# A change to a kernel

A Trainium2 kernel in raw Bass. Each change is traced through the code before it is run; then its result is given, and at the end why.

## The inputs

From the reference program:

~~~python
D_MODEL = 1024
BATCH = 1
SEQ = 128
DEPTH = 2
DEC_BATCH = 1
DEC_SEQ = 512
PAST_LEN = 128
GRID_W = 64
N_BRANCH = 4
BR_W = 512
H_A = 4
DK_A = 128
DV_A = 128
CHUNK = 64
CONV_K = 3
HY_BANDS = 16
HY_EMB = 1 + 2 * HY_BANDS
HY_FF = 64
H_C = 4
DH_C = 128
WIN_R = 8
WIN_C = 16
H_D = 4
DQK_D = 64
DV_D = 128
Q_BLOCK = 128
ROPE_BASE = 10000.0
EPS = 1e-6
N_A = 4 * BR_W + 4 * H_A
N_B = 4 * BR_W
N_C = 4 * BR_W
N_D = 4 * BR_W
N_IN = N_A + N_B + N_C + N_D
kernel_name = 'hybrid_prefix_diffusion_trunk_step'
~~~

The reference program's inputs, by name, type and shape:

~~~text
x_prompt: float32 [1, 128, 1024]
x_sample: float32 [1, 512, 1024]
state_gdn: float32 [1, 2, 2, 4, 128, 128]
cache_nat_kv: float32 [1, 2, 2, 4, 128, 128]
cache_diff_kv: float32 [1, 2, 2, 4, 128, 128]
c: float32 [1, 1024]
c_ctx: float32 [1024]
w_mod: float32 [2, 1024, 3072]
b_mod: float32 [2, 3072]
g_pre: float32 [2, 1024]
g_post: float32 [2, 1024]
w_in: float32 [2, 1024, 8208]
gdn_conv: float32 [2, 3, 1536]
gdn_a_log: float32 [2, 2, 4]
gdn_dt_bias: float32 [2, 2, 4]
gdn_norm: float32 [2, 128]
hy_conv: float32 [2, 3, 1536]
hy_w1: float32 [2, 33, 64]
hy_b1: float32 [2, 64]
hy_w2: float32 [2, 64, 64]
hy_b2: float32 [2, 64]
hy_w3: float32 [2, 64, 1024]
hy_b3: float32 [2, 1024]
hy_decay: float32 [2, 1024]
hy_skip: float32 [2, 2, 512]
nat_rpb: float32 [2, 4, 15, 31]
diff_lam: float32 [2, 4, 64]
diff_norm: float32 [2, 128]
w_branch: float32 [2, 4, 512, 1024]
w_merge: float32 [2, 1024, 4096]
b_merge: float32 [2, 4096]
w_out: float32 [2, 1024, 1024]
~~~

## The kernel

This version passes the check below. Parts that the changes do not touch are left out, as marked.

~~~python
import concourse.bass as bass
from concourse import mybir
from contextlib import ExitStack
import math
import numpy as np
DEPTH, D, NT, SAMPLE, PROMPT = 2, 1024, 640, 512, 128
TILES, KT, HEADS, W = 5, 8, 4, 128
GRID_W, WIN_R, WIN_C = 64, 8, 16
BANDS, HY_EMB, HY_FF = 16, 33, 64
EPS = 1e-6
LEVELS = 7
SP1 = NT + 1
# ... lines 13 to 18 stand in the diff
SPLIT_BLOCKS = 4 * BRANCH_BLOCKS + OUT_BLOCKS
RAW_BLOCKS = MOD_BLOCKS + SPLIT_BLOCKS
# ... lines 21 to 24 left out
def program(nc, I, O):
# ... lines 26 to 28 left out
    with ctx:
        def sb(name, shape, dt=f32):
            return ctx.enter_context(nc.sbuf_tensor(name, [shape[0], int(np.prod(shape[1:]))], dt))
        def view(t, *dims, at=0):
            n = int(np.prod(dims))
            names = "abcd"[:len(dims)]
            return t[:, at:at + n].rearrange(
                "p (" + " ".join(names) + ") -> p " + " ".join(names),
# ... lines 37 to 44 stand in the diff
        y_hi, y_lo = view(y_hi_t, HEADS, NT), view(y_lo_t, HEADS, NT)
        merged_t = sb("merged", [128, KT, NT])
        merged = view(merged_t, KT, NT)
        tmp640 = sb("tmp640", [128, NT])
        ident, ones = sb("ident", [128, 128]), sb("ones", [128, 128])
        tri_t, strict_t = sb("tri", [128, 2, 128]), sb("strict", [128, 2, 128])
        tri, strict = view(tri_t, 2, 128), view(strict_t, 2, 128)
        level_t, level_now = sb("level", [128, LEVELS, 384], u8), sb("level_now", [128, 384], u8)
        level, level_v = view(level_t, LEVELS, 384), view(level_now, 3, 128)
        swap = sb("swap", [128, 128])
        dist = sb("dist", [128, TILES])
        neg_half = sb("neg_half", [128, 16])
        small_t = sb("small", [128, DEPTH * HEADS, NSMALL])
        small = view(small_t, DEPTH * HEADS, NSMALL)
        vecs_t = sb("vecs", [128, DEPTH, NVEC])
        vecs = view(vecs_t, DEPTH, NVEC)
        cond_raw, cond = sb("cond_raw", [128, KT * 2]), sb("cond", [128, KT * 2])
# ... lines 62 to 69 left out
        ab_s = sb("ab_s", [128, 10, 40])
# ... lines 71 to 88 left out
        psum_a = [ctx.enter_context(nc.psum_tensor(f"proj{i}", [128, 1024], f32)) for i in range(2)]
        M = ctx.enter_context(nc.psum_tensor("mix", [128, 2048], f32))
        passed = {n: ctx.enter_context(nc.semaphore(f"passed_{n}")) for n in ("SP", "Pool", "PE", "Activation", "DVE")}
        class Signal:
            all = []
            def __init__(self, name, per_layer, first=0, step=1):
                self.sem = ctx.enter_context(nc.semaphore(name))
                self.per, self.step = per_layer, step
                self.first = max(first, 1) if step == 1 else 0
                Signal.all.append(self)
            def at(self, layer, n):
                return layer * (self.per * self.step) + n * self.step + self.first
        def held(eng):
# ... lines 102 to 114 stand in the diff
        rope_in = [Signal(f"rope_in{i}", 1, step=16) for i in range(2)]
        consts_in = Signal("consts_in", 0, step=16)
# ... lines 117 to 119 left out
        mod_row, mod_t = Signal("mod_row", MOD_BLOCKS // 4), Signal("mod_t", 1)
# ... lines 121 to 125 left out
        xt_mm = Signal("xt_mm", KT)
        ht_raw = Signal("ht_raw", KT)
        h_ready = Signal("h_ready", KT)
# ... lines 129 to 131 left out
        gc_mm = Signal("gc_mm", 1)
# ... lines 133 to 136 left out
        hid_mm = Signal("hid_mm", 2)
        hid_arg = Signal("hid_arg", 2)
        hid_sin = Signal("hid_sin", 2)
# ... lines 140 to 161 left out
                      ("s", "mx", "p", "pn", "pt_mm", "pt"))
        Dd = attention("D", ("in0", "in1", "kv0", "kv1"), ("tr", "vt", "rope", "ss", "rn", "on", "ot", "y", "stored"),
# ... lines 164 to 170 stand in the diff
        x_back = Signal("x_back", 1, step=16)
        x_reload = Signal("x_reload", 1, step=16)
# ... lines 173 to 176 left out
        feat = pre.take(NT)[0:HY_EMB]
        hy_w12 = pre.take(2 * HY_FF)[0:HY_FF]
        hid_tmp = pre.take(2, NT)[0:HY_FF]
# ... lines 180 to 182 left out
        gate_b = end.take(2, D)
        y_cm = end.take(2, NT)
        diag = end.take(16, 128)
# ... lines 186 to 218 left out
        t1, t2 = view(tmp640, 4, 128), view(gate_sg_t, 4, 128)
# ... lines 220 to 228 left out
        d_o = c_.take(TILES, 128)
        d_sq = c_.take(NT)
        cosT, sinT = c_.take(512), c_.take(512)
        rope_tmp = c_.take(512)
# ... lines 233 to 244 stand in the diff
            eng.wait_ge(started, 1)
        block = ctx.enter_context(nc.Block())
        @block.sync
        def _(sp):
            for s in Signal.all:
                if s.per and s.first:
# ... lines 251 to 257 stand in the diff
                sp.wait_ge(hi_ready.sem, hi_ready.at(layer, 0))
# ... lines 259 to 270 stand in the diff
                    held(sp)
                    sp.wait_ge(lo_ready.sem, lo_ready.at(layer, n - RING + 1))
                    held(sp)
                    load(static % RING, src)
                for b in range(4):
                    with sp.Fori(0, HEADS) as h:
                        for s in range(UNIT):
                            stream(h * UNIT + (base(b) + s), s, I["w_in"][layer, b, h * UNIT + s, :, :])
                    with sp.Fori(0, 2) as i:
                        for s in range(6):
                            stream(i * 6 + (base(b) + HEADS * UNIT + s), s, I["w_mb"][layer, b, i * 6 + s, :, :])
                with sp.Fori(0, OUT_BLOCKS // RING) as i:
                    for s in range(RING):
                        stream(i * RING + (base(4) + s), s, I["w_out"][layer, i * RING + s, :, :])
        @block.gpsimd
        def _(pool):
            P = nc.gpsimd
            start(pool)
            for dst, src in ((ident, I["ident"]), (ones, I["ones"]), (tri_t, I["tri"]), (strict_t, I["strict"]),
# ... lines 290 to 297 stand in the diff
            pool.dma_start(O["x"][SAMPLE:NT, :], I["x_prompt"]).then_inc(x_out.sem, 16)
# ... lines 299 to 304 stand in the diff
                P.tensor_tensor(stat[:, 0:cols], stat[:, 0:cols], neg_half[:, 0:cols], ALU.pow).then_inc(done_sig.sem, done_sig.step)
            with pool.Fori(0, DEPTH) as layer:
                if True:
                    pool.dma_start(lam_in[:, :], I["lam"][layer, :, :].to_broadcast([128, 256])).then_inc(layer_in2[0].sem, layer_in2[0].step)
                    pool.dma_start(ab_w[:, :], I["ab_w"][layer, :, :]).then_inc(layer_in2[1].sem, layer_in2[1].step)
                    pool.dma_start(hy_w12[0:HY_FF, :], I["w12"][layer, :, :]).then_inc(layer_in2[2].sem, layer_in2[2].step)
                    pool.dma_start(feat[:, :], I["feat"]).then_inc(layer_in2[3].sem, layer_in2[3].step)
                power(layer, x_sq, 1, x_rn, 5)
                pool.wait_ge(h_ready.sem, h_ready.at(layer, KT))
                held(pool)
                pool.wait_ge(hid_sin.sem, hid_sin.at(layer, 2))
                held(pool)
                P.memset(pad, 0.0).then_inc(pad_zero.sem, pad_zero.step)
                with pool.Fori(0, HEADS) as h:
                    it = layer * HEADS + h
                    if True:
                        pool.wait_ge(A_su.sem, A_su.at(layer, h * 5))
                        held(pool)
                        pool.dma_start(S, I["state"][layer, h, :, :].rearrange("p (a b) -> p a b", a=2)).then_inc(A_s_in.sem, A_s_in.step)
# ... lines 324 to 336 left out
                    P.drain().then_inc(A_stored.sem, A_stored.step)
                pool.wait_ge(A_y.sem, A_y.at(layer, HEADS))
                held(pool)
                for i, (dst, src) in enumerate(((F_s, "F_s"), (F_p, "F_p"), (Fi_s, "Fi_s"), (Fi_p, "Fi_p"))):
                    pool.dma_start(dst, I[src].rearrange("p (a b) -> p a b", b=dst.shape[-1]) if len(dst.shape) == 3
                                                 else I[src].rearrange("p (a b c) -> p a b c", b=6, c=128)).then_inc(B_const[i].sem, B_const[i].step)
                pool.dma_start(w3[0:65], I["w3"][layer, :, :].rearrange("p (a b) -> p a b", a=4)).then_inc(layer_in2[4].sem, layer_in2[4].step)
                pool.dma_start(dec_abs, I["decay"][layer, :, :].rearrange("o (a b) -> o a b", a=4).to_broadcast([128, 4, 256])).then_inc(layer_in2[5].sem, layer_in2[5].step)
                pool.wait_ge(B_y.sem, B_y.at(layer, HEADS))
                held(pool)
                with pool.Fori(0, HEADS) as h:
                    pool.wait_ge(C["y"].sem, C["y"].at(layer, h))
                    held(pool)
                    pool.dma_start(ctx_k, I["nat_kT"][layer, h, :, :]).then_inc(C["in0"].sem, C["in0"].step)
                    pool.dma_start(ctx_v, I["nat_v"][layer, h, :, :]).then_inc(C["in1"].sem, C["in1"].step)
                    pool.dma_start(bias, I["bias"][layer, h, :, :]).then_inc(C["in2"].sem, C["in2"].step)
# ... lines 353 to 360 left out
                    P.drain().then_inc(C["stored"].sem, C["stored"].step)
                pool.wait_ge(C["y"].sem, C["y"].at(layer, HEADS))
                held(pool)
                pool.dma_start(cosT, I["cos"]).then_inc(rope_in[0].sem, rope_in[0].step)
                pool.dma_start(sinT, I["sin"]).then_inc(rope_in[1].sem, rope_in[1].step)
                with pool.Fori(0, HEADS) as h:
                    pool.wait_ge(Dd["y"].sem, Dd["y"].at(layer, h))
                    held(pool)
                    pool.dma_start(ctx_k, I["diff_kT"][layer, h, :, :]).then_inc(Dd["in0"].sem, Dd["in0"].step)
                    pool.dma_start(ctx_v, I["diff_v"][layer, h, :, :]).then_inc(Dd["in1"].sem, Dd["in1"].step)
# ... lines 371 to 378 left out
                    P.drain().then_inc(Dd["stored"].sem, Dd["stored"].step)
# ... lines 380 to 390 left out
        def _(pe):
# ... lines 392 to 394 left out
            def mm(out, l, r, start=True, stop=True):
                return T.matmul(out, l, r, start=start, stop=stop)
# ... lines 397 to 407 left out
            def project(layer, n, p, static, pstatic, parts=None):
                pe.wait_ge(hi_ready.sem, hi_ready.at(layer, n + 1))
                pe.wait_ge(lo_ready.sem, lo_ready.at(layer, n + 1))
                pe.wait_ge(proj_taken.sem, proj_taken.at(layer, p - 1))
                args = (static, h_hi_v, h_lo_v, KT, 0, psum_a[pstatic % 2])
                if parts is None:
                    product(*args).then_inc(block_done.sem, block_done.step)
                    return None
                def piece(i):
                    last = product(*args, part=range(i * KT // parts, (i + 1) * KT // parts))
                    if i == parts - 1:
                        last.then_inc(block_done.sem, block_done.step)
                return piece
            with pe.Fori(0, DEPTH) as layer:
                if True:
                    pe.wait_ge(cond_ready.sem, 1)
                    pe.wait_ge(ytm.sem, ytm.at(layer, 0))
                    held(pe)
# ... lines 426 to 435 stand in the diff
                                last = mm(M[:, bass.ds(i * 16 + (1536 + 8 * g + 2 * s), 2)], gate_sg[0:2, g, 128 * s:128 * s + 128], ident[0:2, 0:2])
                    pe.drain().then_inc(mod_t.sem, mod_t.step)
# ... lines 438 to 441 left out
                for k in range(KT):
                    at = 1024 * (k % 2)
                    if k >= 2:
                        pe.wait_ge(ht_raw.sem, ht_raw.at(layer, k - 1))
# ... lines 446 to 462 stand in the diff
                    for j, (w, x) in enumerate(((ab_w_hi, h_hi_v), (ab_w_hi, h_lo_v), (ab_w_lo, h_hi_v))):
                        a, z = k == 0 and j == 0, k == KT - 1 and j == 2
# ... lines 465 to 479 stand in the diff
                held(pe)
                with pe.Fori(0, HEADS) as h:
# ... lines 482 to 547 left out
                    piece = unit(0, h, 5, 4)
# ... lines 549 to 573 left out
                def merge(b, y_sig):
                    pe.wait_ge(y_sig.sem, y_sig.at(layer, HEADS))
                    held(pe)
                    def pair(i, q, ahead=True):
# ... lines 578 to 582 left out
                        for s in range(2):
                            pe.wait_ge(merged_step.sem, merged_step.at(layer, step + s - 1))
                            last = product(q, y_hi, y_lo, HEADS, HEADS * s, M[:, 1024 * s:1024 * s + NT])
                            last.then_inc(*((br_mm.sem, br_mm.step) if s == 0 else (block_done.sem, block_done.step)))
# ... lines 587 to 610 left out
                with pe.Fori(0, HEADS) as h:
                    pe.wait_ge(B_y.sem, B_y.at(layer, h))
                    pe.wait_ge(merged_step.sem, merged_step.at(layer, 8))
# ... lines 614 to 621 left out
                    for r in range(2):
                        if r == 0:
                            pe.wait_ge(B_conv.sem, B_conv.at(layer, h * 3 + 1))
                            src = [B_c[:, 0, x:x + 128] for x in CONV_TILE]
                        else:
                            pe.wait_ge(B_z1.sem, B_z1.at(layer, h + 1))
                            src = [z1[:, 128 * t:128 * t + 128] for t in range(TILES)]
# ... lines 629 to 641 left out
                with pe.Fori(0, HEADS) as h:
                    unit(2, h, 2)
                    pe.wait_ge(C["y"].sem, C["y"].at(layer, h))
                    pe.wait_ge(merged_step.sem, merged_step.at(layer, 16))
                    pe.wait_ge(proj_taken.sem, proj_taken.at(layer, h * UNIT + (pbase(2) + 3)))
                    for t in range(TILES):
                        tr(M[:, 1024 + 128 * t:1152 + 128 * t], vT[:, 128 * t:128 * t + 128])
                    tr(M[:, 1664:1792], kT[:, SAMPLE:NT]).then_inc(C["tr"].sem, C["tr"].step)
                    for i in range(3):
                        pe.wait_ge(C[f"in{i}"].sem, C[f"in{i}"].at(layer, h + 1))
                    def scores(m):
# ... lines 653 to 658 left out
                        else:
                            mm(M[:, 512:640], q, kT[:, SAMPLE:NT]).then_inc(C["s"].sem, C["s"].step)
# ... lines 661 to 680 left out
                with pe.Fori(0, HEADS) as h:
                    unit(3, h, 2)
                    pe.wait_ge(Dd["y"].sem, Dd["y"].at(layer, h))
                    pe.wait_ge(merged_step.sem, merged_step.at(layer, 24))
                    pe.wait_ge(proj_taken.sem, proj_taken.at(layer, h * UNIT + (pbase(3) + 3)))
# ... lines 686 to 689 left out
                    tr(M[:, 1664:1792], kT[:, SAMPLE:NT]).then_inc(Dd["tr"].sem, Dd["tr"].step)
# ... lines 691 to 693 left out
                    pe.wait_ge(proj_taken.sem, proj_taken.at(layer, h * UNIT + (pbase(3) + 4)))
# ... lines 695 to 707 left out
                    piece = unit(3, h, 4, 4)
                    for m in range(5):
# ... lines 710 to 715 left out
                        first = 0 if m < 4 else 4
                        for t in range(first, TILES):
# ... lines 718 to 720 left out
                        for t in range(first, TILES):
                            v = ctx_v if (t == 4 and m < 4) else v_t[:, t, :]
                            last = mm(M[:, NT:NT + 128], PT[:, t, 0:128], v, t == first, t == 4)
# ... lines 724 to 729 left out
                    last.then_inc(Dd["ot"].sem, Dd["ot"].step)
                merge(3, Dd["y"])
# ... lines 732 to 738 stand in the diff
                        last = tr(M[:, 1024 * (n % 2) + 128 * t:1024 * (n % 2) + 128 * t + 128],
# ... lines 740 to 750 stand in the diff
                        back(n - 1)
                back(OUT_BLOCKS - 1)
        @block.scalar
        def _(act):
# ... lines 755 to 761 stand in the diff
            def split_hi(layer, n, static):
                r, s = static % RING, static % SPLITS
                act.wait_ge(raw_in[r].sem, raw_in[r].at(layer, raw_uses(n, static)))
                act.wait_ge(block_done.sem, block_done.at(layer, n - SPLITS + 1))
                copy(w_hi[:, s, :, :], raw[:, r, :, :]).then_inc(hi_ready.sem, hi_ready.step)
            def taken(instruction):
                instruction.then_inc(proj_taken.sem, proj_taken.step)
            act.wait_ge(x_in.sem, 2 * x_in.step)
            with act.Fori(0, DEPTH) as layer:
                def rows(g):
                    act.wait_ge(mod_mm.sem, mod_mm.at(layer, 4 * g + 4))
                    copy(gate_sg[0:2, g % 2, 0:512], M[0:2, 512 * (g % 2):512 * (g % 2) + 512]).then_inc(mod_row.sem, mod_row.step)
# ... lines 774 to 778 left out
                last.then_inc(x_ss.sem, x_ss.step)
                for g in range(3, MOD_BLOCKS // 4):
# ... lines 781 to 788 stand in the diff
                    act.wait_ge(xt_mm.sem, xt_mm.at(layer, k + 1))
                    if k >= 2:
                        act.wait_ge(h_ready.sem, h_ready.at(layer, k - 1))
                    A.activation(gate_sg[:, k % 2, 0:SAMPLE], M[:, at:at + SAMPLE], ACT.Identity,
# ... lines 793 to 803 stand in the diff
                A.activation(exp_alog[:, :], vecs[:, layer, V_ALOG:V_ALOG + 8], ACT.Exp)
# ... lines 805 to 814 stand in the diff
                    copy(pad[:, 1:1 + SAMPLE], p[:, 0:SAMPLE])
                    taken(copy(pad[:, 2 + SAMPLE:2 + NT], p[:, SAMPLE:NT]))
                def unit_hi(b, h, j):
                    split_hi(layer, h * UNIT + (base(b) + j), j)
                def head_block(b, h, j):
                    if j >= 2:
                        unit_hi(b, h, j + 2)
                    act.wait_ge(block_done.sem, block_done.at(layer, h * UNIT + (base(b) + j + 1)))
                    return psum_a[j % 2]
                with act.Fori(0, HEADS) as h:
# ... lines 825 to 833 left out
                    copy(A_tmv[:, :, 4, :], M[:, 1536:1920].rearrange("p (w c) -> p w c", w=3)).then_inc(A_tm.sem, A_tm.step)
# ... lines 835 to 839 left out
                    copy(kqT, M[:, 0:1280].rearrange("p (t j c) -> p t j c", t=5, j=2)).then_inc(A_kqt.sem, A_kqt.step)
# ... lines 841 to 843 left out
                    for d, t in groups:
                        copy(Qn[:, d, t, :], dec[:, d, t, :], -1.0).then_inc(A_qn.sem, A_qn.step)
                    with act.Fori(1, LEVELS) as lv:
                        for gi, (d, t) in enumerate(groups):
                            act.wait_ge(A_q.sem, A_q.at(layer, h * (3 * (LEVELS - 1)) + lv * 3 + (gi - 2)))
                            src = M[:, 512 * gi:512 * gi + (512 if gi < 2 else 256)].rearrange("p (d t c) -> p d t c", c=128, d=1 if gi < 2 else 2)
                            copy(Qn[:, d, t, :], src, -1.0).then_inc(A_qn.sem, A_qn.step)
                    act.wait_ge(A_wt_mm.sem, A_wt_mm.at(layer, h + 1))
                    copy(Qn[:, :, 0:4, :], M[:, 0:1024].rearrange("p (d t c) -> p d t c", d=2, t=4), -1.0).then_inc(A_wt.sem, A_wt.step)
                    for n in range(5):
                        act.wait_ge(A_va.sem, A_va.at(layer, h * 5 + (n + 1)))
                        copy(vn, M[:, 1024:1280].rearrange("p (d c) -> p d c", d=2)).then_inc(A_vn.sem, A_vn.step)
                    unit_hi(0, h, 7)
                def merge(b):
                    def pair(i, q, ahead=True):
                        n = i * 6 + (base(b) + HEADS * UNIT + 3 * q)
                        step = i * 4 + (8 * b + 2 * q)
                        for s in range(2):
                            act.wait_ge(block_done.sem, block_done.at(layer, n + s + 1))
                            act.wait_ge(merged_step.sem, merged_step.at(layer, step + s - 1))
# ... lines 864 to 878 left out
                with act.Fori(0, HEADS) as h:
# ... lines 880 to 886 left out
                    copy(Hf, M[:, 0:2048].rearrange("p (f o c) -> p f o c", f=8, o=2)).then_inc(B_h.sem, B_h.step)
                    p = head_block(1, h, 3)
                    for r in range(2):
                        act.wait_ge(B_tr.sem, B_tr.at(layer, h * 2 + (r + 1)))
                        copy(vt_b, M[:, 1024:1664].rearrange("p (t c) -> p t c", t=5)).then_inc(B_vt.sem, B_vt.step)
# ... lines 892 to 897 left out
                def evacuate(b, X_, h):
# ... lines 899 to 903 left out
                    copy(k_p, M[:, 1664:1792]).then_inc(X_["vt"].sem, X_["vt"].step)
# ... lines 905 to 908 left out
                with act.Fori(0, HEADS) as h:
# ... lines 910 to 917 left out
                    for m in range(5):
# ... lines 919 to 921 left out
                        if m < 4:
                            copy(PT[:, :, 128 * m:128 * m + 128], M[:, 1024:1664].rearrange("p (t c) -> p t c", t=5)).then_inc(C["pt"].sem, C["pt"].step)
                        else:
                            copy(PTp, M[:, 1536:1664]).then_inc(C["pt"].sem, C["pt"].step)
# ... lines 926 to 929 left out
                with act.Fori(0, HEADS) as h:
                    evacuate(3, Dd, h)
                    gate(3, Dd, h)
                    def probs(m):
                        if m >= 2:
                            act.wait_ge(Dd["pt_mm"].sem, Dd["pt_mm"].at(layer, h * 5 + (m - 1)))
                        cols = slice(0 if m < 4 else SAMPLE, NT)
# ... lines 937 to 942 left out
                    for m in range(5):
# ... lines 944 to 947 left out
                        copy(PT[:, f:TILES, 0:128], M[:, 128 * f:NT].rearrange("p (t c) -> p t c", c=128)).then_inc(Dd["pt"].sem, Dd["pt"].step)
                        if m < 4:
                            probs(m + 1)
                    unit_hi(3, h, 6)
# ... lines 952 to 958 stand in the diff
                        act.wait_ge(yt_mm.sem, yt_mm.at(layer, n - 1))
                    taken(copy(y_cm[:, n % 2, :], psum_a[n % 2][:, 0:NT]))
                    if n < OUT_BLOCKS - 2:
                        split_hi(layer, base(4) + n + 2, n + 2)
                act.wait_ge(ytm.sem, ytm.at(layer, OUT_BLOCKS))
                held(act)
                for t in range(TILES):
                    A.drain()
                    last = A.activation(psum_a[0][:, :], y_tm[:, t, :], ACT.Square, accum_out=stat[:, t:t + 1])
                last.then_inc(y_ss.sem, y_ss.step)
        @block.vector
        def _(dve):
            V = nc.vector
# ... lines 972 to 978 stand in the diff
            def mul(out, a_, b_):
                return tt(out, a_, b_, ALU.mult)
            def add(out, a_, b_):
                return tt(out, a_, b_, ALU.add)
            def fence():
                held(dve)
                dve.drain()
# ... lines 986 to 991 left out
            def split_lo(layer, n, static):
                r, s = static % RING, static % SPLITS
                dve.wait_ge(raw_in[r].sem, raw_in[r].at(layer, raw_uses(n, static)))
                dve.wait_ge(hi_ready.sem, hi_ready.at(layer, n + 1))
                tt(w_lo[:, s, :, :], raw[:, r, :, :], w_hi[:, s, :, :].bitcast(f32), ALU.subtract).then_inc(lo_ready.sem, lo_ready.step)
            def split_y(h, sig):
# ... lines 998 to 1000 left out
                tt(y_lo[:, h, :], tmp640[:, :], y_hi[:, h, :].bitcast(f32), ALU.subtract).then_inc(sig.sem, sig.step)
# ... lines 1002 to 1011 left out
            with dve.Fori(0, DEPTH) as layer:
# ... lines 1013 to 1017 left out
                V.tensor_reduce(lam_s[:, 0:2], tmp640[:, 0:128].rearrange("p (a c) -> p a c", a=2), AX.X, ALU.add).then_inc(lam_v.sem, lam_v.step)
# ... lines 1019 to 1025 left out
                tt(lam_s[:, 4:5], lam_s[:, 3:4], lam_s[:, 2:3], ALU.subtract)
                V.tensor_scalar(lam_s[:, 5:6], vec(V_LAM), -1.0, 1.0, ALU.mult, ALU.add)
                fence()
                tt(lam_s[:, 4:5], lam_s[:, 4:5], vec(V_LAM), ALU.subtract)
# ... lines 1030 to 1034 left out
                mul(gate_post, mod[:, 16:24, :].rearrange("p k g -> p g k"), over(vec(V_POST, 8).unsqueeze(1), 2, 8)).then_inc(mod_ready.sem, mod_ready.step)
                dve.wait_ge(layer_in2[1].sem, layer_in2[1].at(layer, 1))
# ... lines 1037 to 1051 stand in the diff
                    V.tensor_scalar(turns, x, 1.0 / (2 * math.pi), MAGIC, ALU.mult, ALU.add)
                    fence()
                    V.tensor_scalar(turns, turns, MAGIC, None, ALU.subtract)
                    fence()
                    V.scalar_tensor_tensor(x, turns, -6.28125, x, ALU.mult, ALU.add)
                    fence()
# ... lines 1058 to 1071 stand in the diff
                fence()
                V.scalar_tensor_tensor(ab(8), ab(6), -1.0, ab(6), ALU.mult, ALU.max).then_inc(ab_v.sem, ab_v.step)
                dve.wait_ge(ab_l.sem, ab_l.at(layer, 1))
                V.scalar_tensor_tensor(ab(6), ab(6), 0.0, ab(8), ALU.max, ALU.add)
                V.tensor_scalar(ab(9), ab(9), 1.0, None, ALU.add)
                fence()
# ... lines 1078 to 1090 stand in the diff
                    fence()
                    V.scalar_tensor_tensor(out, pad[:, 0:SP1], w(0), out, ALU.mult, ALU.add)
                    fence()
                    V.scalar_tensor_tensor(out, pad[:, 2:2 + SP1], w(2), out, ALU.mult, ALU.add).then_inc(sig.sem, sig.step)
                with dve.Fori(0, HEADS) as h:
                    def col(i, d, t=None):
                        if t is None:
                            return ab_s[:, bass.ds(h * 5 + (40 * i + 20 * d), 5)]
                        return ab_s[:, bass.ds(h * 5 + (40 * i + 20 * d + t), 1)]
                    for j in range(3):
                        if j == 2:
                            unit_lo(layer, 0, h, 4)
                        dve.wait_ge(proj_taken.sem, proj_taken.at(layer, h * UNIT + (pbase(0) + j + 1)))
# ... lines 1104 to 1141 left out
                    def update(lv, kind="inner"):
# ... lines 1143 to 1149 left out
                        first = kind == "first"
# ... lines 1151 to 1186 left out
                    dve.wait_ge(A_ot.sem, A_ot.at(layer, h + 1))
                    fence()
# ... lines 1189 to 1198 stand in the diff
                            else:
                                dve.wait_ge(block_done.sem, block_done.at(layer, n + 3))
                            dve.wait_ge(proj_taken.sem, proj_taken.at(layer, p + s + 1))
                            br, out = M[:, 1024 * s:1024 * s + NT], merged[:, i * 4 + (2 * q + s), :]
                            if b == 0:
                                last = mul(out, gate_sg[:, s, :], br)
                            else:
                                fence()
                                mul(tmp640[:, :], gate_sg[:, s, :], br)
# ... lines 1208 to 1213 stand in the diff
                            split_lo(layer, n + 5, q + 5)
                            split_lo(layer, n + 6, q + 6)
                    if b < 3:
                        with dve.Fori(0, 2) as i:
# ... lines 1218 to 1225 left out
                parts = ((slice(0, SAMPLE), slice(0, SAMPLE)), (slice(SAMPLE, NT), slice(SAMPLE + 1, SP1)))
                with dve.Fori(0, HEADS) as h:
# ... lines 1228 to 1232 left out
                    for j in range(4):
                        if j >= 2:
                            unit_lo(layer, 1, h, j + 2)
                        if j < 3:
                            dve.wait_ge(proj_taken.sem, proj_taken.at(layer, h * UNIT + (pbase(1) + j + 1)))
                            convolve(B_c[:, j, :], h, 9 + 3 * j, B_conv)
                    re, im = (M[:, x:x + 512].rearrange("p (f c) -> p f c", f=4) for x in (1024, 1536))
                    for r in range(2):
# ... lines 1241 to 1252 left out
                        if r == 0:
                            dve.wait_ge(proj_taken.sem, proj_taken.at(layer, h * UNIT + (pbase(1) + 4)))
# ... lines 1255 to 1273 left out
                with dve.Fori(0, HEADS) as h:
                    unit_lo(layer, 2, h, 4)
                    dve.wait_ge(C["in2"].sem, C["in2"].at(layer, h + 1))
                    def logits(m):
# ... lines 1278 to 1285 left out
                        V.tensor_reduce(stat[:, m:m + 1], s if m < 4 else s[:, SAMPLE:NT], AX.X, ALU.max, negate=True).then_inc(C["mx"].sem, C["mx"].step)
# ... lines 1287 to 1303 left out
                with dve.Fori(0, HEADS) as h:
# ... lines 1305 to 1317 left out
                    def maxima(m):
                        dve.wait_ge(Dd["s"].sem, Dd["s"].at(layer, h * 5 + (m + 1)))
                        first = 0 if m < 4 else SAMPLE
# ... lines 1321 to 1327 left out
                    for m in range(5):
                        dve.wait_ge(Dd["p"].sem, Dd["p"].at(layer, h * 5 + (m + 1)))
                        first = 0 if m < 4 else SAMPLE
# ... lines 1331 to 1347 left out
                    V.scalar_tensor_tensor(tmp640[:, :], M[:, 0:NT], lam_s[:, 5:6], gT, ALU.mult, ALU.mult)
                    split_y(h, Dd["y"])
                    unit_lo(layer, 3, h, 7)
# ... lines 1351 to 1361 stand in the diff
                    dve.wait_ge(yt_mm.sem, yt_mm.at(layer, n + 1))
                    V.tensor_copy(y_tm[:, :, 128 * n:128 * n + 128],
# ... lines 1364 to 1367 left out
                dve.wait_ge(gate_bc.sem, gate_bc.at(layer, 1))
                for t in range(TILES):
                    V.scalar_tensor_tensor(y_tm[:, t, :], y_tm[:, t, :], stat[:, t:t + 1], gate_b[:, int(t == 4), :], ALU.mult, ALU.mult)
# ... lines 1371 to 1467 left out
def kernel(**inputs):
# ... lines 1469 to 1473 left out
    I = {k[3:]: nc.dram_tensor(k, v.shape, mybir.dt.from_np(v.dtype), kind="ExternalInput").ap() for k, v in arrays.items()}
# ... lines 1475 to 1482 left out
~~~

## The check

Each version is built for the chip and then run in the instruction-level simulator with its race detector on. The run must end, and the outputs must be finite and agree with the reference within bounds. A version can fail by a data race, a semaphore race, a deadlock, NaN or inf, wrong values, a read of memory that it has not written, or a refusal by the build. The simulator fills memory that was never written with NaN and refuses most reads of bytes that still belong to an earlier tile.

## Change 1, to the kernel above

~~~diff
--- before.py
+++ after.py
@@ -13,6 +13,7 @@
 CONV_TILE = [0, 128, 256, 384, 513]
 BIAS_W = 14 * GRID_W
 RING, SPLITS = 2, 2
+MOD_RING = 4
 UNIT, MERGE_BLOCKS = 4, 12
 MOD_BLOCKS, BRANCH_BLOCKS, OUT_BLOCKS = 24, HEADS * UNIT + MERGE_BLOCKS, 8
 BRANCH_PROJ = HEADS * UNIT + 8
@@ -37,8 +38,8 @@
                 **{x: d for x, d in zip(names[:-1], dims[:-1])}) if len(dims) > 1 else t[:, at:at + n]
         h_hi, h_lo = (sb(n, [128, KT, NT], f32r) for n in ("h_hi", "h_lo"))
         h_hi_v, h_lo_v = view(h_hi, KT, NT), view(h_lo, KT, NT)
-        raw_t = sb("raw", [128, RING, KT, 128])
-        raw = view(raw_t, RING, KT, 128)
+        raw_t = sb("raw", [128, MOD_RING, KT, 128])
+        raw = view(raw_t, MOD_RING, KT, 128)
         w_hi_t, w_lo_t = (sb(n, [128, SPLITS, KT, 128], f32r) for n in ("w_hi", "w_lo"))
         w_hi, w_lo = view(w_hi_t, SPLITS, KT, 128), view(w_lo_t, SPLITS, KT, 128)
         y_hi_t, y_lo_t = (sb(n, [128, HEADS, NT], f32r) for n in ("y_hi", "y_lo"))
@@ -102,13 +103,14 @@
             eng.sem_inc(passed[eng.engine.name], 1)
         def per_unit(name, k=1, step=1, first=0):
             return Signal(name, HEADS * k, step=step, first=first)
-        raw_in = [Signal(f"raw_in{s}", RAW_BLOCKS // RING, step=16) for s in range(RING)]
+        raw_in = [Signal(f"raw_in{s}", MOD_BLOCKS // MOD_RING + (SPLIT_BLOCKS // RING if s < RING else 0), step=16)
+                  for s in range(MOD_RING)]
         hi_ready = Signal("weight_hi_ready", SPLIT_BLOCKS, first=RING)
         lo_ready = Signal("weight_lo_ready", SPLIT_BLOCKS, first=RING)
         block_done = Signal("block_done", SPLIT_BLOCKS, first=SPLITS)
         proj_taken = Signal("proj_taken", 4 * BRANCH_PROJ + OUT_BLOCKS, first=2)
-        mod_mm = Signal("mod_mm", MOD_BLOCKS, first=RING)
-        raw_zero = Signal("raw_zero", 0)
+        mod_mm = Signal("mod_mm", MOD_BLOCKS, first=MOD_RING)
+        exponent_set = Signal("exponent_set", 0)
         pad_zero = Signal("pad_zero", 1)
         level_cast = Signal("level_cast", 0)
         x_ss, y_ss = Signal("x_ss", 1), Signal("y_ss", 1)
@@ -164,7 +166,7 @@
                        ("s", "p", "pn", "pt_mm", "pt", "pv", "o"))
         Dd["mx"] = per_unit("D_mx", 10)
         br_mm, merged_step = Signal("branch_mm", 16), Signal("merged_step", 32, first=2)
-        m_split = Signal("merged_split", 1)
+        m_split = Signal("merged_split", KT)
         yt_mm, ytm = Signal("y_t", OUT_BLOCKS), Signal("y_tm", OUT_BLOCKS)
         gate_diag, gate_mm, gate_bc = Signal("gate_diag", 1), Signal("gate_mm", 1), Signal("gate_bc", 1)
         y_sq, y_rn, x_new = Signal("y_sq", 1), Signal("y_rn", 1), Signal("x_new", 1)
@@ -233,12 +235,13 @@
         def raw_uses(n, static):
             if isinstance(n, int):
                 return (MOD_BLOCKS + n) // RING + 1
-            return n // RING + (MOD_BLOCKS // RING + 1)
+            return n // RING + (MOD_BLOCKS // MOD_RING + 1)
         def base(b):
             return b * BRANCH_BLOCKS
         def pbase(b):
             return b * BRANCH_PROJ
         D_scores = (psum_a[1][:, 0:NT], M[:, 1024:1024 + NT])
+        AB_AT, GC_AT = 1664, 1792
         N_CONST = 10 * 16
         started = ctx.enter_context(nc.semaphore("started"))
         def start(eng):
@@ -251,7 +254,6 @@
                     sp.sem_inc(s.sem, s.first)
             sp.drain().then_inc(started, 1)
             start(sp)
-            sp.wait_ge(raw_zero.sem, 1)
             with sp.Fori(0, DEPTH) as layer:
                 def load(slot, src):
                     sp.dma_start(raw[:, slot, :, :], src.rearrange("p (k c) -> p k c", k=KT)).then_inc(raw_in[slot].sem, raw_in[slot].step)
@@ -259,12 +261,12 @@
                 held(sp)
                 sp.wait_ge(lo_ready.sem, lo_ready.at(layer, 0))
                 held(sp)
-                with sp.Fori(0, MOD_BLOCKS // RING) as i:
-                    for s in range(RING):
-                        sp.wait_ge(mod_mm.sem, mod_mm.at(layer, i * RING + (s - 1)))
+                with sp.Fori(0, MOD_BLOCKS // MOD_RING) as i:
+                    for s in range(MOD_RING):
+                        sp.wait_ge(mod_mm.sem, mod_mm.at(layer, i * MOD_RING + (s + 1 - MOD_RING)))
                         held(sp)
-                        load(s, I["w_mod"][layer, i * RING + s, :, :])
-                sp.wait_ge(mod_mm.sem, mod_mm.at(layer, MOD_BLOCKS))
+                        load(s, I["w_mod"][layer, i * MOD_RING + s, :, :])
+                sp.wait_ge(mod_mm.sem, mod_mm.at(layer, MOD_BLOCKS - RING))
                 held(sp)
                 def stream(n, static, src):
                     sp.wait_ge(hi_ready.sem, hi_ready.at(layer, n - RING + 1))
@@ -290,8 +292,7 @@
                              (level_in, I["level"]), (swap, I["swap"]), (dist, I["dist"]), (small_t, I["small"]),
                              (vecs_t, I["vecs"]), (cond_raw, I["cond"])):
                 pool.dma_start(dst[:, :], src).then_inc(consts_in.sem, 16)
-            P.memset(neg_half[:, :], -0.5)
-            P.memset(raw_t[:, :], 0.0).then_inc(raw_zero.sem, raw_zero.step)
+            P.memset(neg_half[:, :], -0.5).then_inc(exponent_set.sem, exponent_set.step)
             pool.dma_start(x_tm[:, 0:4, :], I["x_sample"].rearrange("(t p) d -> p t d", p=128)).then_inc(x_in.sem, x_in.step)
             pool.dma_start(x_tm[:, 4, :], I["x_prompt"]).then_inc(x_in.sem, x_in.step)
             pool.dma_start(O["x"][0:SAMPLE, :], I["x_sample"]).then_inc(x_out.sem, 16)
@@ -299,6 +300,7 @@
             pool.wait_ge(x_out.sem, 32)
             pool.wait_ge(consts_in.sem, N_CONST)
             pool.wait_ge(level_cast.sem, 1)
+            pool.wait_ge(exponent_set.sem, 1)
             def power(layer, start_sig, n_wait, done_sig, cols):
                 pool.wait_ge(start_sig.sem, start_sig.at(layer, n_wait))
                 held(pool)
@@ -426,10 +428,10 @@
                     with pe.Fori(0, MOD_BLOCKS // 8) as i:
                         for g in range(2):
                             for s in range(4):
-                                pe.wait_ge(raw_in[s % RING].sem, raw_in[s % RING].at(layer, i * 4 + (2 * g + s // RING + 1)))
+                                pe.wait_ge(raw_in[s].sem, raw_in[s].at(layer, i * 2 + (g + 1)))
                                 for k in range(KT):
                                     last = mm(M[0:2, 512 * g + 128 * s:512 * g + 128 * s + 128], cond[:, 2 * k:2 * k + 2],
-                                              raw[:, s % RING, k, :], k == 0, k == KT - 1)
+                                              raw[:, s, k, :], k == 0, k == KT - 1)
                                 last.then_inc(mod_mm.sem, mod_mm.step)
                             pe.wait_ge(mod_row.sem, mod_row.at(layer, i * 2 + (g + 1)))
                             for s in range(4):
@@ -446,17 +448,14 @@
                     for t in range(TILES):
                         last = tr(M[:, at + 128 * t:at + 128 * (t + 1)], x_n_v[:, t, 128 * k:128 * (k + 1)])
                     last.then_inc(xt_mm.sem, xt_mm.step)
+                def hidden(j):
+                    src = feat[0:HY_EMB, :] if j == 0 else hid_tmp[0:HY_FF, 0, :]
+                    w = hy_w12[0:HY_EMB, 0:HY_FF] if j == 0 else hy_w12[0:HY_FF, HY_FF:2 * HY_FF]
+                    mm(M[0:HY_FF, 0:SAMPLE], w, src[:, 0:SAMPLE])
+                    mm(M[0:HY_FF, SAMPLE:NT], w, src[:, SAMPLE:NT]).then_inc(hid_mm.sem, hid_mm.step)
                 pe.wait_ge(h_ready.sem, h_ready.at(layer, KT))
                 held(pe)
-                for j in range(2):
-                    src = feat[0:HY_EMB, :] if j == 0 else hid_tmp[0:HY_FF, 0, :]
-                    w = hy_w12[0:HY_EMB, 0:HY_FF] if j == 0 else hy_w12[0:HY_FF, HY_FF:2 * HY_FF]
-                    if j:
-                        pe.wait_ge(hid_sin.sem, hid_sin.at(layer, 1))
-                        held(pe)
-                    mm(M[0:HY_FF, 0:SAMPLE], w, src[:, 0:SAMPLE])
-                    mm(M[0:HY_FF, SAMPLE:NT], w, src[:, SAMPLE:NT]).then_inc(hid_mm.sem, hid_mm.step)
-                    project(layer, j, j, j, j)
+                hidden(0)
                 pe.wait_ge(ab_split.sem, ab_split.at(layer, 1))
                 for k in range(KT):
                     cols = slice(16 * k, 16 * k + 16)
@@ -465,15 +464,24 @@
                         mm(M[0:16, 1024:1024 + SAMPLE], w[:, cols], x[:, k, 0:SAMPLE], a, z)
                         last = mm(M[0:16, 1024 + SAMPLE:1024 + NT], w[:, cols], x[:, k, SAMPLE:NT], a, z)
                 last.then_inc(ab_mm.sem, ab_mm.step)
+                piece = project(layer, 0, 0, 0, 0, 4)
+                piece(0)
                 pe.wait_ge(ab_row.sem, ab_row.at(layer, 1))
                 for t in range(TILES):
-                    last = mm(M[:, 16 * t:16 * t + 16], tmp640[0:16, 128 * t:128 * t + 128], ident[0:16, 0:16])
+                    last = mm(M[:, AB_AT + 16 * t:AB_AT + 16 * t + 16], tmp640[0:16, 128 * t:128 * t + 128], ident[0:16, 0:16])
                 last.then_inc(ab_t.sem, ab_t.step)
+                piece(1)
+                piece(2)
+                pe.wait_ge(hid_sin.sem, hid_sin.at(layer, 1))
+                held(pe)
+                hidden(1)
+                piece(3)
                 pe.wait_ge(ab_v.sem, ab_v.at(layer, 2))
                 g = ab_s[:, 0:40]
                 for d in range(2):
-                    mm(M[:, 512 + 20 * d:512 + 20 * d + 20], tri[:, d, :], ab_s[:, 20 * d:20 * d + 20])
-                mm(M[:, 576:616], ones[:, :], g).then_inc(gc_mm.sem, gc_mm.step)
+                    mm(M[:, GC_AT + 20 * d:GC_AT + 20 * d + 20], tri[:, d, :], ab_s[:, 20 * d:20 * d + 20])
+                mm(M[:, GC_AT + 64:GC_AT + 104], ones[:, :], g).then_inc(gc_mm.sem, gc_mm.step)
+                project(layer, 1, 1, 1, 1)
                 def unit(b, h, j, parts=None):
                     return project(layer, h * UNIT + (base(b) + j), h * UNIT + (pbase(b) + j), j, j, parts)
                 pe.wait_ge(ab_done.sem, ab_done.at(layer, 1))
@@ -732,7 +740,7 @@
                 def back(n):
                     pe.wait_ge(proj_taken.sem, proj_taken.at(layer, pbase(4) + n + 1))
                     if n == 0:
-                        pe.wait_ge(gate_bc.sem, gate_bc.at(layer, 1))
+                        pe.wait_ge(merged_step.sem, merged_step.at(layer, 32))
                     if n >= 2:
                         pe.wait_ge(ytm.sem, ytm.at(layer, n - 1))
                     for t in range(TILES):
@@ -740,11 +748,12 @@
                                   y_cm[:, n % 2, 128 * t:128 * t + 128])
                     last.then_inc(yt_mm.sem, yt_mm.step)
                 pe.wait_ge(gate_diag.sem, gate_diag.at(layer, 1))
-                pe.wait_ge(merged_step.sem, merged_step.at(layer, 32))
+                pe.wait_ge(proj_taken.sem, proj_taken.at(layer, pbase(4)))
                 for n in range(4):
-                    last = mm(M[:, 512 * n:512 * n + 512], ones[:, :], diag[:, 4 * n:4 * n + 4, :])
+                    last = mm(psum_a[n // 2][:, 512 * (n % 2):512 * (n % 2) + 512], ones[:, :], diag[:, 4 * n:4 * n + 4, :])
                 last.then_inc(gate_mm.sem, gate_mm.step)
-                pe.wait_ge(m_split.sem, m_split.at(layer, 1))
+                pe.wait_ge(m_split.sem, m_split.at(layer, KT))
+                pe.wait_ge(gate_bc.sem, gate_bc.at(layer, 1))
                 for n in range(OUT_BLOCKS):
                     project(layer, base(4) + n, pbase(4) + n, n, n)
                     if n:
@@ -755,7 +764,6 @@
             A = nc.scalar
             start(act)
             act.wait_ge(consts_in.sem, N_CONST)
-            act.wait_ge(raw_zero.sem, 1)
             A.activation(cond[:, :], cond_raw[:, :], ACT.Silu).then_inc(cond_ready.sem, cond_ready.step)
             def copy(out, x, scale=1.0):
                 return A.activation(out, x, ACT.Copy, scale=scale)
@@ -781,8 +789,6 @@
                     rows(g)
                 act.wait_ge(lam_v.sem, lam_v.at(layer, 1))
                 A.activation(lam_s[:, 2:4], lam_s[:, 0:2], ACT.Exp).then_inc(lam_e.sem, lam_e.step)
-                split_hi(layer, 0, 0)
-                split_hi(layer, 1, 1)
                 act.wait_ge(mod_ready.sem, mod_ready.at(layer, 1))
                 for k in range(KT):
                     at = 1024 * (k % 2)
@@ -793,11 +799,13 @@
                                  scale=g_scale[:, k, 0:1], bias=mod[:, k, 0:1])
                     A.activation(gate_sg[:, k % 2, SAMPLE:NT], M[:, at + SAMPLE:at + NT], ACT.Identity,
                                            scale=g_scale[:, k, 1:2], bias=mod[:, k, 1:2]).then_inc(ht_raw.sem, ht_raw.step)
-                for j in range(2):
+                    if k in (2, 4):
+                        split_hi(layer, k // 2 - 1, k // 2 - 1)
+                def sine(j):
                     act.wait_ge(hid_arg.sem, hid_arg.at(layer, j + 1))
                     out = hid_tmp[0:HY_FF, 0, :] if j == 0 else hid_t[0:HY_FF, :]
                     A.activation(out, hid_tmp[0:HY_FF, 0, :], ACT.Sin).then_inc(hid_sin.sem, hid_sin.step)
-                    split_hi(layer, 2 + j, 2 + j)
+                sine(0)
                 ab = lambda i: ab_s[:, 40 * i:40 * i + 40]
                 act.wait_ge(ab_v.sem, ab_v.at(layer, 1))
                 A.activation(ab(9), ab(7), ACT.Exp, scale=-1.0)
@@ -805,10 +813,13 @@
                 A.activation(ab(8), ab(8), ACT.Exp, scale=-1.0)
                 A.drain()
                 A.activation(ab(8), ab(8), ACT.Ln, bias=1.0).then_inc(ab_l.sem, ab_l.step)
+                sine(1)
                 act.wait_ge(ab_v.sem, ab_v.at(layer, 3))
                 A.activation(ab(2), ab(8), ACT.Exp)
                 A.activation(ab(3), ab(3), ACT.Exp)
                 A.activation(ab(4), ab(7), ACT.Exp).then_inc(gc_e.sem, gc_e.step)
+                split_hi(layer, 2, 2)
+                split_hi(layer, 3, 3)
                 act.wait_ge(pad_zero.sem, pad_zero.at(layer, 1))
                 def to_pad(conv, h, j, p):
                     act.wait_ge(conv.sem, conv.at(layer, h * 3 + j))
@@ -952,7 +963,8 @@
                     unit_hi(3, h, 7)
                 merge(3)
                 act.wait_ge(gate_mm.sem, gate_mm.at(layer, 1))
-                copy(gate_b, M[:, 0:2048].rearrange("p (g c) -> p g c", g=2)).then_inc(gate_bc.sem, gate_bc.step)
+                copy(gate_b[:, 0, :], psum_a[0][:, :])
+                copy(gate_b[:, 1, :], psum_a[1][:, :]).then_inc(gate_bc.sem, gate_bc.step)
                 for n in range(OUT_BLOCKS):
                     act.wait_ge(block_done.sem, block_done.at(layer, base(4) + n + 1))
                     if n >= 2:
@@ -972,7 +984,6 @@
             V.memset(hid_t[64:65, :], 1.0)
             start(dve)
             dve.wait_ge(consts_in.sem, N_CONST)
-            dve.wait_ge(raw_zero.sem, 1)
             V.tensor_copy(level_t[:, :], level_in).then_inc(level_cast.sem, level_cast.step)
             def tt(out, a_, b_, op):
                 return V.tensor_tensor(out, a_, b_, op)
@@ -1037,15 +1048,15 @@
                 V.tensor_copy(ab_w_hi[:, :], ab_w[:, :])
                 fence()
                 tt(ab_w_lo[:, :], ab_w[:, :], ab_w_hi[:, :].bitcast(f32), ALU.subtract).then_inc(ab_split.sem, ab_split.step)
-                split_lo(layer, 0, 0)
-                split_lo(layer, 1, 1)
                 for k in range(KT):
                     dve.wait_ge(ht_raw.sem, ht_raw.at(layer, k + 1))
                     V.tensor_copy(h_hi_v[:, k, :], gate_sg[:, k % 2, :])
                     fence()
                     tt(h_lo_v[:, k, :], gate_sg[:, k % 2, :], h_hi_v[:, k, :].bitcast(f32), ALU.subtract).then_inc(h_ready.sem, h_ready.step)
+                    if k in (3, 5):
+                        split_lo(layer, k // 2 - 1, k // 2 - 1)
                 x, turns = hid_tmp[0:HY_FF, 0, :], tmp640[0:HY_FF, :]
-                for j in range(2):
+                def argument(j):
                     dve.wait_ge(hid_mm.sem, hid_mm.at(layer, j + 1))
                     V.tensor_scalar(x, M[0:HY_FF, 0:NT], vecs[0:HY_FF, layer, V_HB1 + j:V_HB1 + j + 1], None, ALU.add)
                     fence()
@@ -1058,14 +1069,14 @@
                     V.scalar_tensor_tensor(x, turns, -(2 * math.pi - 6.28125), x, ALU.mult, ALU.add)
                     fence()
                     V.tensor_scalar(x, x, 3.1415925, -3.1415925, ALU.min, ALU.max).then_inc(hid_arg.sem, hid_arg.step)
-                    split_lo(layer, 2 + j, 2 + j)
+                argument(0)
                 ab = lambda i: ab_s[:, 40 * i:40 * i + 40]
                 dht = lambda v: v.rearrange("p (d h t) -> p d h t", d=2, h=4)
                 dve.wait_ge(ab_mm.sem, ab_mm.at(layer, 1))
                 fence()
                 V.tensor_copy(tmp640[0:16, :], M[0:16, 1024:1024 + NT]).then_inc(ab_row.sem, ab_row.step)
                 dve.wait_ge(ab_t.sem, ab_t.at(layer, 1))
-                src = M[:, 0:80].rearrange("p (t d k h) -> p k d h t", t=5, d=2, k=2)
+                src = M[:, AB_AT:AB_AT + 80].rearrange("p (t d k h) -> p k d h t", t=5, d=2, k=2)
                 for d in range(2):
                     add(dht(ab(6))[:, d], src[:, 0, d], over(vecs[:, layer, V_DT + 4 * d:V_DT + 4 * d + 4].unsqueeze(2), 4, 5))
                     V.tensor_copy(dht(ab(7))[:, d], src[:, 1, d])
@@ -1078,13 +1089,16 @@
                 V.reciprocal(ab(1), ab(9))
                 V.scalar_tensor_tensor(ab(0).rearrange("p (a t) -> p a t", t=5), ab(6).rearrange("p (a t) -> p a t", t=5), -1.0,
                                                over(exp_alog[:, :].unsqueeze(2), 8, 5), ALU.mult, ALU.mult).then_inc(ab_v.sem, ab_v.step)
+                argument(1)
                 dve.wait_ge(gc_mm.sem, gc_mm.at(layer, 1))
-                V.tensor_copy(ab(8), M[:, 512:552])
-                V.tensor_copy(ab(7), M[:, 576:616])
+                V.tensor_copy(ab(8), M[:, GC_AT:GC_AT + 40])
+                V.tensor_copy(ab(7), M[:, GC_AT + 64:GC_AT + 104])
                 fence()
                 tt(ab(3), ab(7), ab(8), ALU.subtract).then_inc(ab_v.sem, ab_v.step)
                 dve.wait_ge(gc_e.sem, gc_e.at(layer, 1))
                 mul(ab(5), ab(1), ab(2)).then_inc(ab_done.sem, ab_done.step)
+                split_lo(layer, 2, 2)
+                split_lo(layer, 3, 3)
                 def convolve(out, h, first, sig):
                     w = lambda i: small[:, layer * HEADS + h, first + i:first + i + 1]
                     V.tensor_scalar(out, pad[:, 1:1 + SP1], w(1), None, ALU.mult)
@@ -1189,10 +1203,19 @@
                     V.scalar_tensor_tensor(tmp640[:, :], M[:, 0:NT], vec(V_GDN), A_zb, ALU.mult, ALU.mult)
                     split_y(h, A_y)
                     unit_lo(layer, 0, h, 7)
+                def split_merged(k):
+                    fence()
+                    V.tensor_copy(h_hi_v[:, k, :], merged[:, k, :])
+                    fence()
+                    tt(h_lo_v[:, k, :], merged[:, k, :], h_hi_v[:, k, :].bitcast(f32), ALU.subtract).then_inc(m_split.sem, m_split.step)
                 def merge(b):
                     def pair(i, q, ahead=True):
                         n = i * 6 + (base(b) + HEADS * UNIT + 3 * q)
                         p = i * 4 + (pbase(b) + HEADS * UNIT + 2 * q)
+                        if not ahead:
+                            dve.wait_ge(block_done.sem, block_done.at(layer, n + 2))
+                            for k in range(KT - 2):
+                                split_merged(k)
                         for s in range(2):
                             if s == 0:
                                 dve.wait_ge(br_mm.sem, br_mm.at(layer, i * 2 + (4 * b + q + 1)))
@@ -1208,6 +1231,8 @@
                                 fence()
                                 last = add(out, out, tmp640[:, :])
                             last.then_inc(merged_step.sem, merged_step.step)
+                            if not ahead:
+                                split_merged(KT - 2 + s)
                             if s == 0:
                                 split_lo(layer, n + 4, q + 4)
                         if ahead:
@@ -1351,11 +1376,6 @@
                 mul(diag, over(ident[:, :].unsqueeze(1), 16, 128),
                     over(gate_post_t[:, :].unsqueeze(2), 16, 128)).then_inc(gate_diag.sem, gate_diag.step)
                 merge(3)
-                dve.wait_ge(block_done.sem, block_done.at(layer, base(4)))
-                fence()
-                V.tensor_copy(h_hi[:, :], merged_t[:, :])
-                fence()
-                tt(h_lo[:, :], merged_t[:, :], h_hi[:, :].bitcast(f32), ALU.subtract).then_inc(m_split.sem, m_split.step)
                 for n in range(OUT_BLOCKS):
                     if n < OUT_BLOCKS - 2:
                         split_lo(layer, base(4) + n + 2, n + 2)
~~~

### Trace

1. Hunks in order.
 - `MOD_RING = 4`; `raw` grows from 2 to 4 slots, +8 KiB per partition.
 - `raw_in` becomes 4 signals: 24/4 + 120/2 = 66 uses per layer for slots 0 and 1, and 6 for slots 2 and 3. `mod_mm` first = 4. `raw_zero` is replaced by `exponent_set`.
 - `m_split` is counted 8 per layer.
 - `raw_uses`: one of its two returns is altered. `AB_AT, GC_AT = 1664, 1792` are new.
 - SP: the `raw_zero` wait goes; the modulation loads run over 4 slots; the wait before streaming is 22 blocks.
 - Pool: the raw memset goes, and there is a wait on `exponent_set`.
 - PE: modulation over 4 slots; `hidden`, project 0 and 1, the ab transposes and gc are reordered; the gate matmuls move to `psum_a`.
 - ACT and DVE: splits 0 and 1 move into the k loop, splits 2 and 3 after the ab chain; `sine` and `argument` become functions; the gate copies and the merged split are rearranged.

2. Does the modulation ring recycle a slot too early? `mod_mm` starts at 4. Load n waits for `layer*24 + (n - 3) + 4`. For n = 0 that is 1, for n = 3 it is 4, both met by the initial value. For n = 4 it is 5, so block 0 has been multiplied; for n = 23 it is 24, so block 19 has. Slot n%4 is free each time. PE waits `raw_in[s].at(layer, i * 2 + (g + 1))`: block 0 needs 16, block 23 (i=2, g=1, s=3) needs 96. Six loads per slot give 96.

3. Are slots 0 and 1 free when streaming starts? `mod_mm.at(layer, MOD_BLOCKS - RING)` is 22 + 4 = 26, so blocks 0 to 21 are done. Block 20 was the last in slot 0 and 21 in slot 1. Blocks 22 and 23 sit in slots 2 and 3, which `load(static % RING, src)` never touches. In layer 1, slots 2 and 3 wait for 27 and 28, which is all of layer 0's modulation. No overwrite here.

4. Can two loads share one semaphore while both are in flight? The second load of a slot follows the matmul or the splits that waited for the first load's full count, so each multiple of 16 is reached by one DMA. This matches the DMA page's advice of one semaphore per in-flight slot.

5. The removed `raw_zero`: it covered a memset of `raw`. Each slot is now written in full by `raw[:, slot, :, :]` before a consumer's `raw_in` wait. `neg_half` is covered by `pool.wait_ge(exponent_set.sem, 1)`; the signal has per = 0, so SP does not pre-increment it, and the memset supplies the 1.

6. The moved splits read `raw` under `raw_uses`. The printed function is:
 `if isinstance(n, int): return (MOD_BLOCKS + n) // RING + 1`
 `return n // RING + (MOD_BLOCKS // MOD_RING + 1)`.
 Do both branches give the same count? For n = 0, the second form gives 0 + 6 + 1 = 7, and the first gives 24 // 2 + 1 = 13. Before the change both gave 13, and slot 0 did receive 12 modulation loads. Now it receives 6.

7. Which branch do the first splits take? `split_hi(layer, k // 2 - 1, k // 2 - 1)` at k = 2 passes n = 0, a Python int from a static `range(KT)`. So ACT executes `act.wait_ge(raw_in[r].sem, raw_in[r].at(layer, raw_uses(n, static)))` with r = 0 and layer 0: 13 * 16 = 208.

8. What can `raw_in[0]` reach? Six modulation loads give 96. Stream 0 waits `hi_ready.at(0, -1)` = 1 and `lo_ready.at(0, -1)` = 1, both pre-set to 2, so it loads and slot 0 reaches 112. Stream 1 waits for 2 and goes to slot 1, also 112. Stream 2 waits `hi_ready.at(0, 1)` = 3, which needs split 0. Split 0 is the instruction waiting for 208. Could slot 0 receive anything else? The only increment of `raw_in` in the printed code is in `load`, and SP is held in order at stream 2. `raw_in` has step 16, so first = 0 and no pre-increment. The value stays at 112.

9. Who else stops? ACT reaches this after k = 2's activations, so `ht_raw` stands at 3 increments. DVE goes on to k = 3: its `ht_raw` wait at k + 1 = 4 is unmet. PE halts in its k loop for lack of `ht_raw`. Pool waits for `h_ready.at(layer, KT)`. All engines wait, in layer 0, on any schedule.

10. Later places. The out projection's `split_hi(layer, base(4) + n + 2, n + 2)` is also an int and overcounts by the same 6; it lies behind the first stop. PSUM: `hidden(0)` takes M 0:640, banks 0 and 1; the ab product 1024:1664, banks 2 and 3; AB_AT 1664:1744 and GC_AT 1792:1896 lie in bank 3. The ab transposes follow `ab_row`, after DVE has copied the ab product; gc follows `ab_v` 2, after DVE has read AB_AT. No collision is visible there.

11. Would `sine(1)` and `argument(1)` form a cycle of their own? DVE runs `argument(1)` after `ab_v` 2, which needs `ab_l`; ACT raises `ab_l` before `sine(1)`. PE issues `hidden(1)` after `hid_sin` 1, which `sine(0)` raises first. That order is consistent.

12. Space: `raw` adds 8 KiB and the total cannot be formed, since many allocations are left out. Nothing printed shows a refusal.

13. Weighing: the code before k = 2 shows no race or unwritten read, and the count of 208 against a reachable 112 is certain. The forecast is that the kernel hangs in layer 0 with ACT waiting on `raw_in0` and SP waiting on `weight_hi_ready`.

Verdict before the run: it deadlocks (chance of passing: 3 in 100).

### Result

The version deadlocked.

~~~text
DeadlockException: Deadlock detected!
simulate(): machine quiescent with 16 timeline(s) still parked — deadlock:
  Core 0: ACT waits for SP, SP waits for ACT.
  The program has branches, so an instruction said to be still to come may never run.
  Core 0: ACT is stuck at I-10744 (FusedRegOps, just before kernel.py:769): raw_in0 (Sem105) is 112 and must be >= 208. SP I-205 (DMACopy, kernel.py:259) adds 16 on each pass of its loop, and SP is stuck in that loop at I-311; 21 more instructions would add to it.
  Core 0: SP is stuck at I-311 (EventSemaphore, just before kernel.py:259): weight_hi_ready (Sem109) is 2 and must be >= 3. ACT I-6177 (Activation, kernel.py:769) would add 1, but comes 1 instruction after I-10744, where ACT is stuck; 53 more instructions would add to it.
  Core 0: PL is stuck at I-1251 (EventSemaphore, jus
~~~

## Trying a fix

Steps 6 to 8 found this fault: ACT waits for 208 on raw_in0, which stands at 112, and SP waits for 3 on weight_hi_ready, which stands at 2. The integer branch of raw_uses must count MOD_BLOCKS // MOD_RING modulation loads; one mended return also serves the out projection's calls.

~~~diff
--- before.py
+++ after.py
@@ -235,5 +235,5 @@
         def raw_uses(n, static):
             if isinstance(n, int):
-                return (MOD_BLOCKS + n) // RING + 1
+                return n // RING + (MOD_BLOCKS // MOD_RING + 1)
             return n // RING + (MOD_BLOCKS // MOD_RING + 1)
         def base(b):
~~~

Split 0 now waits for 7 * 16 = 112, which raw_in0 reaches, and split 119 waits for 66 loads, which is the layer's total for slot 1. Integer and loop-valued calls agree. No space or signal is added. What remains is a fault hidden behind the first stop: the reordered ab chain, the gate copies into gate_b before the merge ends, or split_merged. The printed waits appear to order these, but the placement of gate_b rests on left-out lines. Chance of passing: 84 in 100.

The patched version passed the check.

The run confirms that all waits are now met in the simulator; the patched version was not run on a chip. The patch cures the fault: the integer branch now counts the loads that are made. It adds no order, and the four-slot ring and the rest of the change stay. The placement of `gate_b` was a guess at left-out lines; the run reported no fault there.

## Why change 1 failed

The deciding rule comes from the code: a wait must not exceed what can be added before it. Before the change the modulation and the stream shared one ring of depth `RING`, so `(MOD_BLOCKS + n) // RING + 1` and the sum of the two separate counts were equal. A chip would hang too by the code's own arithmetic (not run), since the waits close a cycle on any schedule.

The trace in hindsight. Steps 6 to 8 decided it, and they hold. One slip, in step 3: "wait for 27 and 28, which is all of layer 0's modulation". With 4 preset, 27 covers blocks 0 to 22 and only 28 covers all 24; each still frees its own slot. Step 10's overcount of 6 in the out projection is real and has the same source; the patched version lacks it. Its run shows no race in the PSUM uses of step 10 and no cycle in the order of step 11 in the simulator, and the build accepts the space left open in step 12.

To carry over. When a ring's depth changes, recompute every branch of the helper that turns a block number into a semaphore count, and compare each, for the first block, with the loads that can be made before that wait.
